# A change to a kernel

A Trainium2 kernel in raw Bass. Each change is traced through the code before it is run; then its result is given, and at the end why.

## The inputs

From the reference program:

~~~python
D_MODEL = 1024
BATCH = 1
SEQ = 2048
DEPTH = 2
MIX_WIDTH = D_MODEL
POOL_WINDOWS = (2, 4, 8, 16)
POOL_WIDTH = MIX_WIDTH // 2
POOL_GROUP = POOL_WIDTH // len(POOL_WINDOWS)
HGRN_WIDTH = MIX_WIDTH - POOL_WIDTH
HGRN_EXPAND = 128
HGRN_HEADS = HGRN_WIDTH // HGRN_EXPAND
HGRN_HEAD_I = HGRN_WIDTH // HGRN_HEADS
HGRN_FDIM = HGRN_HEADS * HGRN_EXPAND
HGRN_CHUNK = 64
EVEN_IN = POOL_WIDTH + 2 * HGRN_FDIM + HGRN_WIDTH + MIX_WIDTH
RWKV_HEAD = 64
RWKV_HEADS = MIX_WIDTH // RWKV_HEAD
DECAY_LORA = 64
ICL_LORA = 64
VALUE_LORA = 32
N_EVEN = (DEPTH + 1) // 2
N_ODD = DEPTH // 2
NORM_EPS = 1e-6
LNX_EPS = 64e-5
F32 = jnp.float32
kernel_name = "hybrid_pool_hgrn2_rwkv7_adaln"
_drawn_inputs = setup_inputs
def setup_inputs(seed: int = 0) -> dict:
    key = jax.random.key(seed)
    ks = iter(jax.random.split(key, 32))
    def nrm(shape, scale):
        return scale * jax.random.normal(next(ks), shape, F32)
    D, W = D_MODEL, MIX_WIDTH
    return {
        "x": nrm((BATCH, SEQ, D), 1.0),
        "c": nrm((BATCH, D), 1.0),
        "ada_w": nrm((DEPTH, D, 3 * D), D ** -0.5),
        "ada_b": nrm((DEPTH, 3 * D), 0.01),
        "pre_g": 1.0 + nrm((DEPTH, D), 0.05),
        "post_g": 1.0 + nrm((DEPTH, D), 0.05),
        "ev_w_in": nrm((N_EVEN, D, EVEN_IN), D ** -0.5),
        "ev_w_out": nrm((N_EVEN, W, D), W ** -0.5),
        "pool_w": nrm((N_EVEN, len(POOL_WINDOWS), POOL_GROUP, POOL_GROUP), POOL_GROUP ** -0.5),
        "pool_scale": 1.0 + nrm((N_EVEN, POOL_WIDTH), 0.1),
        "hgrn_lb_logits": nrm((N_EVEN, HGRN_FDIM), 0.5),
        "hgrn_onorm_g": 1.0 + nrm((N_EVEN, HGRN_WIDTH), 0.05),
        "rw_mu": jax.random.uniform(next(ks), (N_ODD, 6, D), F32),
        "rw_w_rkvz": nrm((N_ODD, 4, D, W), D ** -0.5),
        "rw_w0": jax.random.uniform(next(ks), (N_ODD, W), F32, -5.0, 0.0),
        "rw_w1": nrm((N_ODD, D, DECAY_LORA), D ** -0.5),
        "rw_w2": nrm((N_ODD, DECAY_LORA, W), 0.1 * DECAY_LORA ** -0.5),
        "rw_a0": nrm((N_ODD, W), 0.1),
        "rw_a1": nrm((N_ODD, D, ICL_LORA), D ** -0.5),
        "rw_a2": nrm((N_ODD, ICL_LORA, W), 0.1 * ICL_LORA ** -0.5),
        "rw_k_k": 0.85 + nrm((N_ODD, W), 0.05),
        "rw_k_a": 1.0 + nrm((N_ODD, W), 0.05),
        "rw_r_k": nrm((N_ODD, RWKV_HEADS, RWKV_HEAD), 0.1),
        "rw_lnx_g": 1.0 + nrm((N_ODD, W), 0.05),
        "rw_lnx_b": nrm((N_ODD, W), 0.01),
        "rw_w_out": nrm((N_ODD, W, D), W ** -0.5),
        "rw_v0": nrm((N_ODD - 1, W), 0.1),
        "rw_v1": nrm((N_ODD - 1, D, VALUE_LORA), D ** -0.5),
        "rw_v2": nrm((N_ODD - 1, VALUE_LORA, W), 0.1 * VALUE_LORA ** -0.5),
    }
def setup_inputs(seed=0):
    import zlib
    import numpy as np
    out = dict(_drawn_inputs(seed))
    spreads = {}
    factors = {'ada_b': 2.941,
     'rw_w1': 7.691,
     'rw_w2': 8.0,
     'rw_a0': 2.972,
     'rw_lnx_g': 3.032,
     'rw_lnx_b': 8.0}
    for name, (base, spread) in spreads.items():
        noise = np.random.default_rng([zlib.crc32(name.encode()), seed]).standard_normal(out[name].shape)
        drawn = base * np.exp(spread * noise) if base else spread * noise
        out[name] = jnp.asarray(drawn.astype(out[name].dtype))
    for name, factor in factors.items():
        out[name] = (out[name] * factor).astype(out[name].dtype)
    return out
~~~

## The kernel

This version passes the check below. Parts that the changes do not touch are left out, as marked.

~~~python
from contextlib import ExitStack
import concourse.bass as bass
import concourse.mybir as mybir
from concourse.alu_op_type import AluOpType as ALU
ACT = mybir.ActivationFunctionType
F32 = mybir.dt.float32
I32 = mybir.dt.int32
U8 = mybir.dt.uint8
ds = bass.ds
P = 128
D = 1024
KC = D // P
SEQ = 2048
TB = 512
JT = TB // P
HG = 4
RP = 8
NP = 6
HC = 128
LEVELS = 7
# ... lines 21 to 36 stand in the diff
BANKM = [("lo", 0), ("rk", 0)] + [x for v in range(SEQ // TB * RP)
                                  for x in [("bk", v)] + ([("rk", v + 1)] if v + 1 < SEQ // TB * RP else [])
                                  + ([("lo", (v + 3) // RP)] if (v + 3) % RP == 0 and v + 3 < SEQ // TB * RP else [])] \
    + [("var", SEQ // TB * RP - 1)]
def turn(order, what, v):
    return order.index((what, v))
# ... lines 43 to 59 left out
NU = NB * RP
LORA_SLOT = 0
OUT1_ORDER = [2, 0, 1, 3, 4, 5, 6, 7]
def slot_uses():
    uses = [[x for b in range(NB) for x in ([("hg", b, g) for g in range(HG)] if s < NP else []) + [("o0", b)]]
            for s in range(SLOTS)]
    for v in range(NU):
        b, p = v // RP, v % RP
        if p == 0:
            uses[0].append(("lo", b))
        for i, m in enumerate("krvz"):
            uses[i].append((m, v))
        for i, last in ((0, 2), (1, 2), (2, 1), (3, 1)):
            if b and p == last:
                uses[i].append(("o", b - 1))
    for i in range(4):
        uses[i].append(("o", NB - 1))
# ... lines 77 to 89 left out
    def wait(self, n=None):
# ... lines 91 to 96 left out
def build(nc, io, n_blocks=SEQ // TB):
    ctx = ExitStack()
    with ctx:
        def sb(name, shape, dt=F32):
            return ctx.enter_context(nc.sbuf_tensor(name, shape, dt))
        bank = [ctx.enter_context(nc.psum_tensor(f"bank{i}", [P, 512], F32)) for i in range(8)]
        MS, XB, UZ, YB = bank[4], bank[5], bank[6], bank[7]
        OB = bank[5]
        LV = [bank[6], bank[7]]
        IV = [bank[2], bank[3]]
# ... lines 107 to 120 left out
        ident64 = sb("ident64", [P, 64])
        cent64 = sb("cent64", [P, 64])
        umask = sb("umask", [P, 32], U8)
        r_Q = sb("r_Q", [P, 2, NCH * 64])
        ident = sb("ident", [P, 128])
# ... lines 126 to 142 left out
        h_uf, h_uq, h_vT, h_ugp, h_ugh = ([hview(TB) for _ in range(2)] for _ in range(5))
        h_U = [hview(16 + TB) for _ in range(2)]
        h_sq, h_sgp, h_e1, h_en, h_l2, h_k, h_cum = (hview(TB) for _ in range(7))
        h_D = [hview(TB) for _ in range(2)]
        h_Z = [hview(TB) for _ in range(2)]
        h_sc, h_ec, h_kd, h_kdT, h_pp, h_sqo, h_rn = (hview(TB) for _ in range(7))
# ... lines 149 to 175 left out
        r_AR = [rview(1024) for _ in range(2)]
        r_BK, r_BKt = rview(1024), rview(1024)
        r_Gs = [rview(2048) for _ in range(2)]
        r_VT = rview(TB)
        r_U, r_xs, r_pm = rview(64), rview(64), rview(64)
        xy_at = rpos[0]
        r_X = rview(TB)
        r_Y = [rview(TB) for _ in range(2)]
        r_bv = [rview(TB) for _ in range(2)]
        r_y, r_yd = rview(TB), rview(TB)
        r_z = [rview(TB) for _ in range(2)]
        r_sw, r_cs, r_av, r_k, r_v, r_r, r_ta, r_tb, r_km = (rview(TB) for _ in range(9))
        r_zs = r_pv = r_tb
        r_kn = r_k
        r_ec = [rview(NCH) for _ in range(2)]
# ... lines 191 to 203 left out
        m_ge = wring[:, 4, 512:640]
        m_le = wring[:, 4, 640:768]
        names = """su_rows su_post su_iota su_tr su_param su_csig su_cond su_lbe su_acc su_accd su_mm
        su_done passed own_dve own_act own_pool r_load h1 h1_save n_std n_xn n_tr n_ev_act n_ev_dve w2_in pw_in
        pw_free hp_ready hp_ev h_sig h_gate h_sp h_en h_enc h_l2 h_lsu h_k h_cum h_ec h_dif h_e h_z h_lv h_lvc h_dk h_ek
# ... lines 209 to 215 stand in the diff
        x_pre = [ctx.enter_context(nc.semaphore(f"x_pre{j}")) for j in range(JT)]
        x_out = [ctx.enter_context(nc.semaphore(f"x_out{j}")) for j in range(JT)]
        r_save = [ctx.enter_context(nc.semaphore(f"r_save{j}")) for j in range(JT)]
        w_in = [ctx.enter_context(nc.semaphore(f"w_in{s}")) for s in range(SLOTS)]
        w_used = [ctx.enter_context(nc.semaphore(f"w_used{s}")) for s in range(SLOTS)]
# ... lines 221 to 238 left out
        def gs_at(c, h):
            return ((2 * (c // 4) + h) * 4 + c % 4) * P
        def first(t, m):
            return t.rearrange("p (a x m) -> p a x m", x=2, m=m)[:, :, 0, :]
        def second(t, m):
            return t.rearrange("p (a x m) -> p a x m", x=2, m=m)[:, :, 1, :]
        def packed(t, m):
            return t.rearrange("p (a m) -> p a m", m=m)
        def half_of(h):
            return slice(64 * h, 64 * h + 64)
        @block.sync
        def _(sp):
            n_rows = 0
            for src, at, dst in (
# ... lines 253 to 263 left out
                sp.dma_start(dst[at:at + src.shape[0], :], src).then_inc(S["su_rows"], 16)
                n_rows += 1
            assert n_rows == 14
            for i in range(2 * KC):
# ... lines 268 to 270 left out
                if i % KC == 0:
                    if i:
                        sp.wait_ge(S["su_accd"], 1)
                    sp.dma_start(postb[i // KC], io["post_g"][i // KC:i // KC + 1, :].to_broadcast([P, D])).then_inc(S["su_post"], 16)
                    sp.dma_start(gpost[i // KC], io["ada_b"][i // KC:i // KC + 1, 2 * D:3 * D].to_broadcast([P, D])).then_inc(S["su_post"], 16)
# ... lines 276 to 388 left out
        def _(pe):
            pe.wait_ge(S["su_iota"], 6)
            pe.wait_ge(S["su_rows"], 14 * 16)
            pe.transpose(MS[:, 0:N_A], rowsA[0:N_A, :], ident[0:N_A, 0:N_A]).then_inc(S["su_tr"], 1)
            pe.transpose(XB[:, 0:N_B], rowsB[0:N_B, :], ident[0:N_B, 0:N_B]).then_inc(S["su_tr"], 1)
# ... lines 394 to 434 left out
            def hgrn_mix(b, g):
# ... lines 436 to 451 left out
                for n in range(LEVELS + 1):
# ... lines 453 to 456 left out
                    for c in range(JT):
                        cc = slice(c * HC, (c + 1) * HC)
# ... lines 459 to 465 left out
                pe.matmul(MS[:, :], poolw[:, :], h_pp, start=True, stop=True).then_inc(S["h_po"], 1)
# ... lines 467 to 469 left out
                for c in range(JT):
                    cc = slice(c * HC, (c + 1) * HC)
# ... lines 472 to 477 left out
                for c in range(JT):
                    cc = slice(c * HC, (c + 1) * HC)
# ... lines 480 to 486 left out
                    pe.matmul(MS[:, 0:HC], h_kdT[:, cc], h_vT[q][:, cc], start=True, stop=True).then_inc(S["h_sz"], 1)
# ... lines 488 to 490 left out
                pe.matmul(MS[:, :], ones[:, :], h_sqo, start=True, stop=True).then_inc(S["h_ss"], 1)
# ... lines 492 to 499 left out
            def out_proj(b, l, early=True):
                if l == 0:
                    pe.wait_ge(S["h_y"], 1 + (b + 1) * HG)
                else:
                    pe.wait_ge(S["r_done"], 1 + (b + 1) * RP)
# ... lines 505 to 523 left out
            def lora_down(B):
# ... lines 525 to 527 left out
                pe.wait_ge(S["ms_free"], turn(BANKM, "lo", B))
                w = wring[:, LORA_SLOT, :].rearrange("p (k e) -> p k e", k=KC)
                for k in range(KC):
                    pe.matmul(MS[0:64, :], w[:, k, 0:64], xmv[2][:, k, :], start=(k == 0), stop=(k == KC - 1))
                    mm = pe.matmul(MS[64:128, :], w[:, k, 64:128], xmv[3][:, k, :], start=(k == 0), stop=(k == KC - 1))
                mm.then_inc(S["ms_ready"], 1)
            def project(v, m, n0, n1):
                w = wring[:, m, :].rearrange("p (k e) -> p k e", k=KC)
                for k in range(n0, n1):
                    if k == 0:
                        if m == PROJ_Z:
                            pe.wait_ge(S["b1_free"], turn(BANK1, "z", v))
                        else:
                            pe.wait_ge(S["b0_free"], turn(BANK0, "krv"[m], v))
                        pe.wait_ge(w_in[m], (use(m, "krvz"[m], v) + 1) * 16)
                    if v % RP == 0:
                        pe.wait_ge(S["mx"], mix_at(v // RP, MIX_K + m) + k + 1)
                    mm = pe.matmul(bank[1 if m == PROJ_Z else 0][:, :], w[:, k, :], xmv[MIX_OF[m]][:, k, :],
                                   start=(k == 0), stop=(k == KC - 1))
                if n1 == KC:
                    mm.then_inc(S["b1_ready"] if m == PROJ_Z else S["b0_ready"], 1)
            def lora_up(v, i):
# ... lines 550 to 552 left out
                pe.wait_ge(S["b1_free"], turn(BANK1, "wa"[i], v))
                r = half_of(i)
                pe.matmul(bank[1][:, :], w2a2[r, v % 2, :], lora[r, :], start=True, stop=True).then_inc(S["b1_ready"], 1)
            def key_sum(v):
                pe.wait_ge(S["r_ksq"], v + 1)
                pe.wait_ge(S["b1_free"], turn(BANK1, "ks", v))
                pe.matmul(bank[1][:, :], blk[:, :], r_ta, start=True, stop=True).then_inc(S["b1_ready"], 1)
            def bonus_sum(v):
                pe.wait_ge(S["r_rk"], v + 1)
                pe.wait_ge(S["ms_free"], turn(BANKM, "rk", v))
                pe.matmul(MS[:, :], blk[:, :], r_ta, start=True, stop=True).then_inc(S["ms_ready"], 1)
            def variance(v):
                pe.wait_ge(S["y_sb"], v + 1)
                if v == NU - 1:
                    pe.wait_ge(S["ms_free"], turn(BANKM, "var", v))
                    pe.matmul(MS[:, :], blk[:, :], r_yd, start=True, stop=True).then_inc(S["ms_ready"], 1)
                else:
                    pe.wait_ge(S["b1_free"], turn(BANK1, "var", v))
                    pe.matmul(bank[1][:, :], blk[:, :], r_yd, start=True, stop=True).then_inc(S["b1_ready"], 1)
            def turn_values(v):
                pe.wait_ge(S["b0_free"], turn(BANK0, "v", v) + 1)
                for c in range(NCH):
                    for h in range(2):
                        r = half_of(h)
# ... lines 577 to 592 stand in the diff
                pe.wait_ge(S["bkt"], v)
                pe.wait_ge(S["ixy"], v * 2 * LV_INV)
                for c in range(NCH):
                    for h in range(2):
                        r = half_of(h)
                        mm = pe.matmul(SCORES[2 * (c // 4) + h][:, c % 4 * P:(c % 4 + 1) * P], r_BK[r, c * P:(c + 1) * P],
                                       r_AR[v % 2][r, c * P:(c + 1) * P], start=True, stop=True)
                        if c % 4 == 3:
# ... lines 601 to 640 stand in the diff
                    else:
                        e = 4 * len(EARLY_K[1])
                        out_early(n_blocks - 1, 1, e * (3 * c + gap) // (3 * NCH), e * (3 * c + gap + 1) // (3 * NCH))
# ... lines 644 to 650 stand in the diff
                    pe.wait_ge(S["bkt"], v + 1)
                    pe.wait_ge(S["ms_free"], turn(BANKM, "bk", v) + 1)
                    pe.wait_ge(S["y_sb"], v)
                    if v + 1 < NU:
                        pe.wait_ge(S["sc_free"], (v + 1) * 4 + 2)
# ... lines 656 to 672 stand in the diff
                mm.then_inc(S["ch_yv"], 1)
# ... lines 674 to 680 stand in the diff
                    mm = pe.matmul(YB[r, cc], r_U[s, :], G[s, g + 64:g + P], start=False, stop=True)
                mm.then_inc(S["y_ready"], 1)
                if c + 1 < NCH:
                    keys_values(c + 1)
                ahead(2)
            def quarter(v, x):
                if v < 0:
                    invert(0, INV_CUT[6 * x], INV_CUT[6 * x + 6])
# ... lines 689 to 691 left out
            def period(v):
                inv, pre = v + 1 < NU, v + 2 < NU
                if v < 0:
                    project(0, PROJ_V, 0, KC)
                    bonus_sum(0)
# ... lines 697 to 705 stand in the diff
                        pe.wait_ge(S["ms_free"], turn(BANKM, "bk", v) + 1)
                        pe.wait_ge(S["v_tok"], v + 1)
                        pe.wait_ge(S["bkt"], v + 1)
                        pe.wait_ge(S["y_sb"], v)
# ... lines 710 to 720 stand in the diff
                        variance(v - 1)
                    if inv:
                        bonus_sum(v + 1)
                        project(v + 1, PROJ_V, 5, 6)
                        scores(v + 1)
                        project(v + 1, PROJ_V, 6, KC)
                if not inv:
                    pe.wait_ge(S["b0_free"], turn(BANK0, "v", v) + 1)
                    pe.wait_ge(S["b1_free"], turn(BANK1, "var", v - 1) + 1)
                quarter(v, 0)
                if pre:
                    lora_up(v + 2, 0)
                    project(v + 2, PROJ_K, 0, KC)
                    lora_up(v + 2, 1)
                quarter(v, 1)
                if pre:
                    key_sum(v + 2)
                    project(v + 2, PROJ_R, 0, KC)
                quarter(v, 2)
                if inv:
                    project(v + 1, PROJ_Z, 0, KC)
                else:
                    pe.wait_ge(S["r_done"], 1 + v)
# ... lines 744 to 760 left out
            project(0, PROJ_K, 0, KC)
            lora_up(0, 1)
            key_sum(0)
            project(0, PROJ_R, 0, KC)
# ... lines 765 to 769 left out
        def _(act):
            own = Own(act, S["own_act"])
            act.wait_ge(S["su_tr"], 2)
            act.copy(PA[:, :], MS[:, 0:N_A]).then_inc(S["su_param"], 1)
            act.copy(PB[:, :], XB[:, 0:N_B]).then_inc(S["su_param"], 1)
# ... lines 775 to 803 left out
            def hgrn_evac(b, g, i):
# ... lines 805 to 810 left out
                act.copy(dst, bank[(NP * q + i) % 4][:, :]).then_inc(S["hp_ev"], 1)
# ... lines 812 to 842 left out
            def hgrn_act(b, g):
# ... lines 844 to 864 left out
                act.copy(h_kdT, MS[:, :]).then_inc(S["h_kdT"], 1)
# ... lines 866 to 874 left out
            def out_squares(b, l, gi):
                n0 = (l * n_blocks + b) * 8
                for j in GROUPS[gi]:
                    for n in (2 * j, 2 * j + 1):
                        act.wait_ge(S["op_ready"], n0 + n + 1)
# ... lines 880 to 897 left out
            def lora_act(B):
                act.wait_ge(S["ms_ready"], turn(BANKM, "lo", B) + 1)
                act.nop().then_inc(w_used[LORA_SLOT], 1)
                act.activation(lora[0:64, :], MS[0:64, :], ACT.Tanh).then_inc(S["lo_r"], 1)
                own(act.copy(lora[64:128, :], MS[64:128, :]))
                own.wait()
                act.nop().then_inc(S["lo_r"], 1)
                act.nop().then_inc(S["ms_free"], 1)
            def mix(B, kind, k0=0, k1=KC):
                for k in range(k0, k1):
                    if k == 0:
# ... lines 909 to 911 left out
                        if kind in (MIX_K, MIX_R):
                            act.wait_ge(S["ms_ready"], turn(BANKM, "lo", B) + 1)
                        elif B:
                            m = {MIX_W: "k", MIX_A: "r", MIX_V: "v", MIX_Z: "z"}[kind]
                            if m == "z":
                                act.wait_ge(S["b1_ready"], turn(BANK1, m, B * RP - 1) + 1)
                            else:
                                act.wait_ge(S["b0_ready"], turn(BANK0, m, B * RP - 1) + 1)
                    c = MIX_MU[kind] * KC + k
                    act.mul(xmv[MIX_TO[kind]][:, k, :], h_in[:, k, 1:1 + TB], omu[:, c:c + 1]).then_inc(S["mx_a"], 1)
            def project_evac(v, m):
                if m == PROJ_Z:
                    act.wait_ge(S["b1_ready"], turn(BANK1, "z", v) + 1)
                    act.nop().then_inc(w_used[m], 1)
                    act.wait_ge(S["r_done"], v)
                    act.copy(r_z[v % 2], bank[1][:, :]).then_inc(S["b1_free"], 1)
                    return
                act.wait_ge(S["b0_ready"], turn(BANK0, "krv"[m], v) + 1)
                act.nop().then_inc(w_used[m], 1)
                act.wait_ge(S["v_tr" if m == PROJ_V else "r_arbk"], v)
                act.copy((r_k, r_r, r_v)[m], bank[0][:, :]).then_inc(S["b0_free"], 1)
            def key_squares(v):
                act.wait_ge(S["b0_free"], turn(BANK0, "k", v) + 1)
                if v:
                    act.wait_ge(S["ms_ready"], turn(BANKM, "rk", v - 1) + 1)
                act.activation(r_ta, r_k, ACT.Square, scale=PB[:, v % RP + ROWS_B["k_k"]:v % RP + ROWS_B["k_k"] + 1]).then_inc(S["r_ksq"], 1)
            def lora_evac(v, i):
                act.wait_ge(S["b1_ready"], turn(BANK1, "wa"[i], v) + 1)
# ... lines 940 to 944 left out
            def gate(v):
                act.wait_ge(S["b1_free"], turn(BANK1, "z", v) + 1)
                act.wait_ge(S["r_arbk"], min(v + 2, NU))
                act.activation(r_zs, r_z[v % 2], ACT.Sigmoid).then_inc(S["r_sig"], 1)
            def y_copy(v):
                act.wait_ge(S["y_ready"], (v + 1) * NCH)
                act.wait_ge(S["r_done"], 1 + v)
                act.copy(r_y, YB[:, :])
                act.activation(r_yd, YB[:, :], ACT.Square).then_inc(S["y_sb"], 1)
            def turned(v):
                act.wait_ge(S["v_tr"], v + 1)
                act.copy(r_VT, XB[:, :]).then_inc(S["v_tok"], 1)
                act.wait_ge(S["ms_ready"], turn(BANKM, "bk", v) + 1)
                act.copy(r_BKt[:, 0:512], MS[:, :]).then_inc(S["ms_free"], 1)
# ... lines 959 to 970 stand in the diff
                        act.copy(xy[:, :, 256 * g:256 * g + 256].rearrange("p z (a x m) -> p z a x m", x=2, m=m)[:, :, :, 0, :],
                                 IV[g][:, 128:384].rearrange("p (z a m) -> p z a m", z=2, m=m)).then_inc(S["ixy"], 1)
                    else:
                        act.copy(second(r_Y[v % 2][:, 256 * g:256 * g + 256], m), packed(IV[g][:, 256:384], m))\
                            .then_inc(S["ixy"], 1)
            def quarter_act(v, x):
                if v < 0:
                    inverse_copies(0, INV_CUT[6 * x], INV_CUT[6 * x + 6])
                    return
                for c in range(2 * x, 2 * x + 2):
                    if c == 0:
                        act.wait_ge(S["r_arbk"], v + 1)
                    act.wait_ge(S["ch_m"], v * NCH + c)
                    act.mul(r_pm, Mall[:, v % RP, :], r_ec[v % 2][:, c:c + 1]).then_inc(S["ch_pm"], 1)
                    if v + 1 < NU:
                        inverse_copies(v + 1, INV_CUT[3 * c], INV_CUT[3 * c + 3])
            def period_act(v):
                inv, pre = v + 1 < NU, v + 2 < NU
                B = (v + 3) // RP
                first, second_ = v + 3 == B * RP and B < n_blocks, v + 2 == B * RP and 0 < B < n_blocks
# ... lines 991 to 1002 left out
                if v >= 1:
                    act.wait_ge(S["b1_ready"], turn(BANK1, "var", v - 1) + 1)
                    act.copy(r_yd, bank[1][:, :]).then_inc(S["b1_free"], 1)
                if inv:
                    project_evac(v + 1, PROJ_V)
# ... lines 1008 to 1022 left out
                if v >= 1:
                    act.wait_ge(S["b1_free"], turn(BANK1, "var", v - 1) + 1)
                    own(act.activation(r_yd, r_yd, ACT.Ln, bias=eps_lnx, scale=1.0 / RC))
# ... lines 1026 to 1028 left out
                if first:
# ... lines 1030 to 1036 left out
                if v >= 1:
                    act.activation(r_yd, r_yd, ACT.Exp, scale=-0.5).then_inc(S["r_var"], 1)
                if first:
                    mix(B, MIX_A)
                quarter_act(v, 3)
                if inv:
                    project_evac(v + 1, PROJ_Z)
                if first:
# ... lines 1045 to 1099 left out
            act.wait_ge(S["ms_ready"], turn(BANKM, "var", NU - 1) + 1)
            own(act.activation(r_yd, MS[:, :], ACT.Ln, bias=eps_lnx, scale=1.0 / RC))
            own.wait()
            act.nop().then_inc(S["ms_free"], 1)
            act.activation(r_yd, r_yd, ACT.Exp, scale=-0.5).then_inc(S["r_var"], 1)
# ... lines 1105 to 1109 left out
        def _(dve):
            own = Own(dve, S["own_dve"])
            V = dve
            def step(ins):
# ... lines 1114 to 1127 left out
            V.tensor_scalar(ident[:, :], m_x, 0.0, None, ALU.is_equal).then_inc(S["su_iota"], 3)
# ... lines 1129 to 1201 left out
            for sem in [S["hp_ev"], S["h_y"], S["h_pooled"], S["pw_free"], S["r_done"], S["w2_free"]] + w_used:
# ... lines 1203 to 1234 left out
            def hgrn_decays(b, g):
# ... lines 1236 to 1240 left out
                V.wait_ge(S["h_rst"], 1)
# ... lines 1242 to 1249 left out
            def hgrn(b, g):
# ... lines 1251 to 1258 left out
                def scores(n):
# ... lines 1260 to 1262 left out
                    if n == 0:
                        V.tensor_tensor(sc, lv, ident[:, None, :].to_broadcast([P, JT, HC]), ALU.mult).then_inc(S["h_lvc"], 1)
# ... lines 1265 to 1292 left out
                V.tensor_tensor(dv, cv, cv[:, :, HC - 1:HC].to_broadcast([P, JT, HC]), ALU.subtract).then_inc(S["h_dk"], 1)
# ... lines 1294 to 1311 left out
                for c in range(JT):
                    V.wait_ge(S["h_sz"], U * JT + c + 1)
                    V.wait_ge(S["h_s"], U * (JT + 1) + c + 1)
                    V.scalar_tensor_tensor(out=Scur[:, :], in0=Scur[:, :], scalar=h_ec[:, c * HC + HC - 1:c * HC + HC],
                                           in1=MS[:, 0:HC], op0=ALU.mult, op1=ALU.add).then_inc(S["h_s"], 1)
# ... lines 1317 to 1322 left out
            def residual(b, l, gi):
# ... lines 1324 to 1326 left out
                for j in range(j0, j1):
# ... lines 1328 to 1331 left out
                    for h in range(2):
# ... lines 1333 to 1336 left out
                        step(V.scalar_tensor_tensor(out=t, in0=bank[n][:, :], scalar=stat[:, 1, 8 + j:9 + j], in1=gpost[l][:, hh],
# ... lines 1338 to 1352 left out
            def cv(t):
                return t.rearrange("p (c t) -> p c t", t=RC)
            def rwkv_scan(v):
                V.wait_ge(S["b1_free"], turn(BANK1, "w", v) + 1)
                step(V.tensor_tensor_scan(r_cs, reset64[:, :], r_sw, 0.0, ALU.mult, ALU.add))
                V.tensor_tensor(r_sw, r_cs, r_sw, ALU.subtract).then_inc(S["r_scan"], 1)
            def rwkv_key(v):
                V.wait_ge(S["b1_free"], turn(BANK1, "a", v) + 1)
                V.wait_ge(S["b0_free"], turn(BANK0, "k", v) + 1)
                step(V.tensor_scalar(r_km, r_av, par("k_a", v), omka[:, v % RP:v % RP + 1], ALU.mult, ALU.add))
                own(V.tensor_tensor(r_km, r_km, r_k, ALU.mult))
                V.wait_ge(S["b1_ready"], turn(BANK1, "ks", v) + 1)
# ... lines 1365 to 1368 left out
            def rwkv_rates(v):
                V.wait_ge(S["r_rs"], v + 1)
                step(V.scalar_tensor_tensor(out=r_kn, in0=r_k, scalar=par("k_k", v), in1=r_tb, op0=ALU.mult, op1=ALU.mult))
                V.nop().then_inc(S["k_used"], 1)
                own(V.tensor_tensor(r_av, r_kn, r_av, ALU.mult))
                V.wait_ge(S["b0_free"], turn(BANK0, "r", v) + 1)
                V.scalar_tensor_tensor(out=r_ta, in0=r_r, scalar=par("r_k", v), in1=r_km, op0=ALU.mult, op1=ALU.mult)\
                    .then_inc(S["r_rk"], 1)
            def rwkv_operands(v):
                V.wait_ge(S["r_dec"], v + 1)
                if v:
                    V.wait_ge(S["ms_ready"], turn(BANKM, "bk", v - 1) + 1)
                    V.wait_ge(S["bk_tr"], v)
                ar, bk = (t.rearrange("p (c x t) -> p c x t", x=2, t=RC) for t in (r_AR[v % 2], r_BK))
                own.wait()
                own(V.tensor_copy(r_ec[v % 2][:, :, None], cv(r_cs)[:, :, RC - 1:RC]))
                own(V.scalar_tensor_tensor(out=ar[:, :, 0, :], in0=cv(r_kn), scalar=-1.0, in1=cv(r_sw), op0=ALU.mult, op1=ALU.mult))
                own(V.tensor_tensor(ar[:, :, 1, :], cv(r_r), cv(r_cs), ALU.mult))
                for h in range(2):
                    r = half_of(h)
                    own(V.tensor_tensor(bk[r, :, h, :], cv(r_km)[r], cv(r_pv)[r], ALU.mult))
                    own(V.tensor_tensor(bk[r, :, 1 - h, :], cv(r_av)[r], cv(r_pv)[r], ALU.mult))
                own.wait()
                V.nop().then_inc(S["r_arbk"], 1)
            def rwkv_masks(v):
                G, Y = r_Gs[v % 2], r_Y[v % 2]
                if v > 1:
                    V.wait_ge(S["y_ready"], (v - 1) * NCH)
                for i in range(4):
                    V.wait_ge(S["sc_ready"], v * 4 + i + 1)
                    V.tensor_tensor(G[:, i * 512:(i + 1) * 512].rearrange("p (n e) -> p n e", e=P),
                                    SCORES[i][:, :].rearrange("p (n e) -> p n e", e=P),
                                    gmask[:, None, :].to_broadcast([P, 4, P]), ALU.mult).then_inc(S["sc_free"], 1)
                V.wait_ge(S["x_set"], v + 1)
# ... lines 1403 to 1434 stand in the diff
                    V.tensor_copy(r_xs, XB[:, 0:64]).then_inc(S["ch_xs"], 1)
                    ahead(c, 0)
                    V.wait_ge(S["ch_u"], v * NCH + c + 1)
                    V.tensor_copy(r_U, XB[:, 64:128]).then_inc(S["ch_us"], 1)
                    ahead(c, 1)
                    V.wait_ge(S["ch_z"], v * NCH + c + 1)
                    V.wait_ge(S["ch_pm"], v * NCH + c + 1)
                    V.scalar_tensor_tensor(out=M, in0=UZ[:, 0:64], scalar=r_ec[v % 2][:, c:c + 1],
                                           in1=r_pm, op0=ALU.mult, op1=ALU.add).then_inc(S["ch_m"], 1)
                    ahead(c, 2)
            def rwkv_gate(v):
                V.wait_ge(S["r_sig"], v + 1)
                own(V.tensor_tensor(r_z[v % 2], r_z[v % 2], r_zs, ALU.mult))
            def rwkv_finish(v):
                V.wait_ge(S["r_var"], v + 1)
                step(V.scalar_tensor_tensor(out=r_y, in0=r_y, scalar=par("lnx_g", v), in1=r_yd, op0=ALU.mult, op1=ALU.mult))
                step(V.scalar_tensor_tensor(out=r_y, in0=r_y, scalar=par("lnx_b", v), in1=r_bv[v % 2], op0=ALU.add, op1=ALU.add))
                V.tensor_tensor(yTv[:, v % RP, :], r_y, r_z[v % 2], ALU.mult).then_inc(S["r_done"], 1)
            def rwkv_bonus(v):
                V.wait_ge(S["ms_ready"], turn(BANKM, "rk", v) + 1)
                V.wait_ge(S["b0_free"], turn(BANK0, "v", v) + 1)
                V.tensor_tensor(r_bv[v % 2], MS[:, :], r_v, ALU.mult).then_inc(S["ms_free"], 1)
            def rwkv_period(v):
                inv, pre = v + 1 < NU, v + 2 < NU
                B = (v + 3) // RP
                first, second_ = v + 3 == B * RP and B < n_blocks, v + 2 == B * RP and 0 < B < n_blocks
                third = v + 1 == (v + 1) // RP * RP and 0 < v + 1 < NU
                if inv:
# ... lines 1463 to 1470 left out
                if inv:
# ... lines 1472 to 1482 left out
                if first:
# ... lines 1484 to 1491 left out
                if inv:
                    rwkv_bonus(v + 1)
                if first:
# ... lines 1495 to 1541 left out
        def _(gp):
            own = Own(gp, S["own_pool"])
            gp.iota(i_s, [[0, 128]], base=0, channel_multiplier=1).then_inc(S["su_iota"], 1)
            gp.iota(i_t, [[1, 128]], base=0, channel_multiplier=0).then_inc(S["su_iota"], 1)
            gp.iota(i_r, [[1, TB]], base=0, channel_multiplier=0).then_inc(S["su_iota"], 1)
            def windows(b, gg, q):
# ... lines 1548 to 1550 left out
                gp.wait_ge(S["h_pooled"], 1 + U)
                gp.wait_ge(S["hp_ev"], 1 + U * NP + PROJ_U + 1)
                own(gp.tensor_copy(uu[:, 0:16], halo[:, g:g + 1, :]))
                own.wait()
                own(gp.tensor_copy(halo[:, g:g + 1, :], uu[:, TB:TB + 16]))
                src = uu
                for w in range(HG):
                    o = 1 << w
                    lo = 2 * o - 1
                    ins = gp.tensor_tensor(ws[:, w, lo:528], src[:, lo:528], src[:, lo - o:528 - o], ALU.add)
# ... lines 1561 to 1563 left out
                gp.nop().then_inc(S["h_win"], 1)
                own.restart()
            own(gp.memset(reset128, 1.0))
            own.wait()
            gp.memset(reset128.rearrange("p (c t) -> p c t", t=HC)[:, :, 0:1], 0.0).then_inc(S["h_rst"], 1)
            for b in range(n_blocks):
                if b:
                    gp.wait_ge(S["h_y"], 1 + b * HG)
                for j in range(JT):
                    gp.dma_start(xm[:, XP + j * D:XP + (j + 1) * D], x_v[b:b + 1][0][:, j, :]).then_inc(x_pre[j], 16)
                for gg in range(HG // 2):
                    for q in range(2):
                        windows(b, gg, q)
            gp.wait_ge(S["h1_save"], n_blocks * 16)
# ... lines 1578 to 1584 stand in the diff
                for t in (r_X, r_Y[v % 2]):
                    own(gp.tensor_copy(t.rearrange("p (c e) -> p c e", e=64), ident64[:, None, :].to_broadcast([P, NCH, 64])))
# ... lines 1587 to 1593 stand in the diff
_INS = ["x", "c", "ada_w", "ada_b", "pre_g", "post_g", "ev_w_in", "ev_w_out", "pool_w", "pool_scale", "hgrn_lb_logits",
        "hgrn_onorm_g", "rw_mu", "rw_w_rkvz", "rw_w0", "rw_w1", "rw_w2", "rw_a0", "rw_a1", "rw_a2", "rw_k_k", "rw_k_a",
        "rw_r_k", "rw_lnx_g", "rw_lnx_b", "rw_w_out"]
def kernel(**inputs):
    import numpy as _np
# ... lines 1599 to 1611 left out
~~~

## The check

Each version is built for the chip and then run in the instruction-level simulator with its race detector on. The run must end, and the outputs must be finite and agree with the reference within bounds. A version can fail by a data race, a semaphore race, a deadlock, NaN or inf, wrong values, a read of memory that it has not written, or a refusal by the build. The simulator fills memory that was never written with NaN and refuses most reads of bytes that still belong to an earlier tile. The race detector takes semaphore waits and drains, with what follows from them, as order. Queue order serves between TensorE's matmuls and transposes, except in the row-tile case below; on another engine it does not order a compute instruction's write after an earlier compute instruction's read, whatever the distance. It also counts as data races, when nothing orders them, two engines on one PSUM bank and 32-partition quadrant, reads included; two matmuls from different row tiles of one tiling mode into one bank and quadrant; and two Pool instructions in which different Q7 cores both read or both write the same 16 partitions, the cores being counted from each operand's start partition. A wait on an engine's compute instruction covers its earlier compute instructions. Most reads of SBUF or PSUM bytes last written under another tensor's name are refused, padding included.

## Change 1, to the kernel above

~~~diff
--- before.py
+++ after.py
@@ -21,16 +21,27 @@
 RC = 64
 NCH = TB // RC
 LV_INV = 5
-INV_PARTS = 6 * LV_INV
+INV_PARTS = 4 * LV_INV
 ARENA = 19760
 GROUPS = [(0, 1), (2,), (3,)]
 EARLY_K = [[0, 1, 2, 4, 5, 6], [0, 1, 2, 3, 4, 5, 6]]
 PROJ_K, PROJ_R, PROJ_V, PROJ_Z = range(4)
-QUARTER_INV = [[2, 1, 2, 1, 2, 0], [2, 1, 2, 1, 2, 0], [2, 1, 1, 1, 2, 0], [2, 1, 1, 1, 2, 0]]
+QUARTER_INV = [[1, 0, 1, 0, 2, 1], [1, 0, 2, 1, 0, 1], [2, 1, 0, 1, 0, 2], [1, 0, 1, 0, 1, 1]]
 INV_CUT = [0]
 for _n in sum(QUARTER_INV, []):
     INV_CUT.append(INV_CUT[-1] + _n)
 assert INV_CUT[-1] == INV_PARTS
+def inverse_part(n):
+    if n == 0:
+        return 0, 0
+    k, i = 1 + (n - 1) // 4, (n - 1) % 4
+    return k, i + (k == LV_INV and i == 2)
+COPY_CUT = [[] for _ in range(3 * NCH)]
+for _x in range(3 * NCH):
+    for _n in range(INV_CUT[_x], INV_CUT[_x + 1]):
+        if inverse_part(_n)[1] == 0:
+            COPY_CUT[_x].append((inverse_part(_n)[0], 0))
+            COPY_CUT[_x if _x % 6 == 5 else _x + 1].append((inverse_part(_n)[0], 1))
 BANK0 = [(m, v) for v in range(SEQ // TB * RP) for m in "krv"]
 BANK1 = [x for v in range(SEQ // TB * RP) for x in ([("var", v - 3)] if v >= 3 else []) + [("w", v), ("a", v), ("ks", v)]
          + ([("z", v - 1)] if v else [])] + [(m, SEQ // TB * RP - i) for m, i in (("var", 3), ("z", 1), ("var", 2))]
@@ -209,7 +220,7 @@
         h_kd h_kt h_kdT h_qd h_win h_pp h_po h_pooled h_s h_sz h_o h_osq h_ss h_rn h_y op_ready op_std ob
         mx_a mx lo_in lo_r b0_ready b0_free b1_ready b1_free ms_ready ms_free w2_free
         r_ksq r_tbm r_rs r_scan r_dec k_used r_rk r_arbk v_tr v_tok bk_tr bkt sc_ready sc_free
-        h_rst x_set q_set y0 iq_ready iq ixy_ready ixy ch_x ch_xs ch_yv ch_u ch_us ch_z ch_m ch_pm y_ready y_sb r_sig r_var r_done""".split()
+        h_rst x_set q_set y0 iq_ready iqo_ready iq ixy_ready ixo_ready ixy ch_x ch_xs ch_yv ch_u ch_us ch_z ch_m ch_pm y_ready y_sb r_sig r_var r_done""".split()
         S = {n: ctx.enter_context(nc.semaphore(n)) for n in names}
         su_ada = [ctx.enter_context(nc.semaphore(f"su_ada{i}")) for i in range(4)]
         x_in = [ctx.enter_context(nc.semaphore(f"x_in{j}")) for j in range(JT)]
@@ -577,16 +588,17 @@
                         mm = pe.matmul(XB[r, c * RC:(c + 1) * RC], r_v[r, c * RC:(c + 1) * RC], cent64[r, :],
                                        start=True, stop=True)
                 mm.then_inc(S["v_tr"], 1)
-            def turn_keys(v, x):
+            def turn_keys(v):
                 pe.wait_ge(S["r_arbk"], v + 1)
-                if x:
-                    pe.wait_ge(S["ch_m"], v * NCH)
-                else:
-                    pe.wait_ge(S["ms_free"], turn(BANKM, "bk", v))
-                for c in range(4):
-                    mm = pe.transpose((UZ if x else MS)[:, c * P:(c + 1) * P], r_BK[:, (4 * x + c) * P:(4 * x + c + 1) * P],
-                                      ident[:, :])
-                mm.then_inc(S["bk_tr"] if x else S["ms_ready"], 1)
+                pe.wait_ge(S["ms_free"], turn(BANKM, "bk", v))
+                pe.wait_ge(S["ch_m"], v * NCH)
+                for c in range(NCH):
+                    for h, x in ((0, 0), (1, 1), (0, 1), (1, 0)):
+                        r = half_of(h)
+                        mm = pe.matmul((UZ if h else MS)[half_of(x), c * RC:(c + 1) * RC],
+                                       r_BK[r, c * P + 64 * x:c * P + 64 * x + 64], ident64[r, :], start=True, stop=True)
+                        if c == NCH - 1 and h != x:
+                            mm.then_inc(S["bk_tr"] if h else S["ms_ready"], 1)
             def scores(v):
                 pe.wait_ge(S["r_arbk"], v + 1)
                 pe.wait_ge(S["v_tok"], v)
@@ -601,40 +613,81 @@
                             mm.then_inc(S["sc_ready"], 1)
             def invert(v, n0, n1):
                 G, Y = r_Gs[v % 2], r_Y[v % 2]
+                def tile(c, h):
+                    return half_of(1 - h), half_of(h if c >= 4 else 1 - h), slice(c * 64, c * 64 + 64), c % 4 * 32
+                def start_of(c, h, k):
+                    p, q, cc, at = tile(c, h)
+                    return pe.matmul(packed(IV[c // 4][q if k else p, at:at + 32], 1 << k), G[p, gs_at(c, h):gs_at(c, h) + 64],
+                                     first(X[p, cc] if k else ident64[p, :], 1 << k), start=True, stop=True)
+                def columns(c, h, k):
+                    p, q, cc, at = tile(c, h)
+                    return pe.matmul(packed(IV[c // 4][p, 128 + at:160 + at], 1 << k), Y[q, cc], first(r_Q[q, k % 2, cc], 1 << k),
+                                     start=True, stop=True)
+                def transposes(c, h, k):
+                    p, q, cc, at = tile(c, h)
+                    return pe.matmul(packed(IV[c // 4][q, 256 + at:288 + at], 1 << k), r_Q[q, k % 2, cc], second(Y[q, cc], 1 << k),
+                                     start=True, stop=True)
+                X = r_X
                 for n in range(n0, n1):
-                    k, i = (0, n) if n < 2 else (1 + (n - 2) // 6, (n - 2) % 6)
-                    g = i if i < 2 else i % 2 if k == LV_INV else (i - 2) // 2
-                    m = 1 << k
-                    each = [(c, h, half_of(1 - h), slice(c * 64, c * 64 + 64), (c - 4 * g) * 32)
-                            for c in range(4 * g, 4 * g + 4) for h in range(2)]
-                    if i < 2:
+                    k, step = inverse_part(n)
+                    if step == 0:
                         if k == 0:
                             pe.wait_ge(S["sc_free"], v * 4 + 4)
                         elif k == 1:
-                            pe.wait_ge(S["iq"], v * 12 + g + 1)
+                            pe.wait_ge(S["iq"], v * 12 + 2)
                         else:
-                            pe.wait_ge(S["ixy"], v * 10 + 2 * (k - 2) + g + 1)
-                        for c, h, r, cc, at in each:
-                            mm = pe.matmul(packed(IV[g][r, at:at + 32], m), G[r, gs_at(c, h):gs_at(c, h) + 64],
-                                           first(r_X[r, cc] if k else ident64[r, :], m), start=True, stop=True)
-                        mm.then_inc(S["iq_ready"], 1)
-                        continue
-                    pe.wait_ge(S["iq"], v * 12 + 2 * k + g + 1)
-                    if i % 2 == 0 and k < LV_INV:
+                            pe.wait_ge(S["ixy"], v * 10 + 2 * (k - 2) + 2)
+                        for c in range(4):
+                            for h in range(2):
+                                mm = start_of(c, h, k)
+                                if c == 3:
+                                    mm.then_inc(S["iq_ready"], 1)
+                            for h in range(2):
+                                mm = start_of(c + 4, h, k)
+                                if c == 3 and k != 1:
+                                    mm.then_inc(S["iqo_ready"], 1)
+                            if k == 1:
+                                for h in range(2):
+                                    p, q, cc, at = tile(c + 4, h)
+                                    mm = pe.matmul(IV[1][q, 256 + at:288 + at], ident64[p, :],
+                                                   second(G[p, gs_at(c + 4, h):gs_at(c + 4, h) + 64], 1), start=True, stop=True)
+                                    if c == 3:
+                                        mm.then_inc(S["iqo_ready"], 1)
+                    elif step == 1:
+                        pe.wait_ge(S["iq"], v * 12 + 2 * k + 1)
                         if k == 1:
-                            pe.wait_ge(S["y0"], v + 1)
-                        for c, h, r, cc, at in each:
-                            pe.matmul(packed(IV[g][r, 128 + at:160 + at], m), Y[r, cc], first(r_Q[r, k % 2, cc], m),
-                                      start=True, stop=True)
+                            pe.wait_ge(S["y0"], 2 * v + 1)
+                        for c in range(4):
+                            for h in range(2):
+                                mm = transposes(c, h, k)
+                                if k == LV_INV and c == 3:
+                                    mm.then_inc(S["ixy_ready"], 1)
+                    elif step == 2:
+                        pe.wait_ge(S["iq"], v * 12 + 2 * k + 2)
+                        if k == 1:
+                            pe.wait_ge(S["y0"], 2 * v + 2)
+                        for c in range(4):
+                            for h in range(2):
+                                mm = columns(c, h, k)
+                                if c == 3:
+                                    mm.then_inc(S["ixy_ready"], 1)
+                            for h in range(2):
+                                mm = columns(c + 4, h, k)
+                                if c == 3:
+                                    mm.then_inc(S["ixo_ready"], 1)
                     else:
-                        for c, h, r, cc, at in each:
-                            mm = pe.matmul(packed(IV[g][r, 256 + at:288 + at], m), r_Q[r, k % 2, cc], second(Y[r, cc], m),
-                                           start=True, stop=True)
-                        mm.then_inc(S["ixy_ready"], 1)
+                        pe.wait_ge(S["iq"], v * 12 + 2 * k + 2)
+                        for c in range(4, 8):
+                            for h in range(2):
+                                mm = transposes(c, h, k)
+                                if c == 7:
+                                    mm.then_inc(S["ixy_ready"], 1)
             def chunk(v, c):
                 G, AR, Y, M = r_Gs[v % 2], r_AR[v % 2], r_Y[v % 2], Mall[:, v % RP, :]
                 heads = [(h, half_of(h), half_of(1 - h), gs_at(c, h)) for h in range(2)]
                 cc = slice(c * RC, (c + 1) * RC)
+                def at(c, h):
+                    return half_of(h if c >= 4 else 1 - h)
                 def ahead(gap):
                     if v + 1 < NU:
                         invert(v + 1, INV_CUT[3 * c + gap], INV_CUT[3 * c + gap + 1])
@@ -644,7 +697,7 @@
                 def keys_values(c):
                     for h in range(2):
                         r, g = half_of(h), gs_at(c, h)
-                        pe.matmul(XB[half_of(1 - h), 0:64], G[r, g:g + 64], r_VT[r, c * RC:(c + 1) * RC], start=True, stop=False)
+                        pe.matmul(XB[at(c, h), 0:64], G[r, g:g + 64], r_VT[r, c * RC:(c + 1) * RC], start=True, stop=False)
                 if c == 0:
                     pe.wait_ge(S["ixy"], (v + 1) * 2 * LV_INV)
                     pe.wait_ge(S["v_tok"], v + 1)
@@ -656,17 +709,17 @@
                     keys_values(0)
                 pe.wait_ge(S["ch_m"], v * NCH + c)
                 for h, r, s, g in heads:
-                    mm = pe.matmul(XB[s, 0:64], AR[r, c * P:c * P + 64], M[r, :], start=False, stop=True)
+                    mm = pe.matmul(XB[at(c, h), 0:64], AR[r, c * P:c * P + 64], M[r, :], start=False, stop=True)
                 mm.then_inc(S["ch_x"], 1)
                 pe.wait_ge(S["y_ready"], v * NCH + c)
                 for h, r, s, g in heads:
                     pe.matmul(YB[r, cc], M[r, :], AR[r, c * P + 64:(c + 1) * P], start=True, stop=False)
                 for h, r, s, g in heads:
-                    pe.matmul(UZ[r, 0:64], r_BKt[r, c * P + 64 * h:c * P + 64 * h + 64], r_VT[r, cc], start=True, stop=False)
+                    pe.matmul(UZ[r, 0:64], r_BKt[r, 512 * h + c * RC:512 * h + (c + 1) * RC], r_VT[r, cc], start=True, stop=False)
                 ahead(0)
                 pe.wait_ge(S["ch_xs"], v * NCH + c + 1)
                 for h, r, s, g in heads:
-                    mm = pe.matmul(XB[s, 64:128], Y[s, cc], r_xs[s, :], start=True, stop=True)
+                    mm = pe.matmul(XB[s, 64:128], Y[at(c, h), cc], r_xs[at(c, h), :], start=True, stop=True)
                 mm.then_inc(S["ch_u"], 1)
                 for h, r, s, g in heads:
                     mm = pe.matmul(YB[r, cc], r_VT[r, cc], G[r, g + 64:g + P], start=False, stop=False)
@@ -674,7 +727,7 @@
                 ahead(1)
                 pe.wait_ge(S["ch_us"], v * NCH + c + 1)
                 for h, r, s, g in heads:
-                    mm = pe.matmul(UZ[r, 0:64], r_BKt[s, c * P + 64 * h:c * P + 64 * h + 64], r_U[s, :], start=False, stop=True)
+                    mm = pe.matmul(UZ[r, 0:64], r_BKt[s, 512 * h + c * RC:512 * h + (c + 1) * RC], r_U[s, :], start=False, stop=True)
                 mm.then_inc(S["ch_z"], 1)
                 pe.wait_ge(S["ch_yv"], v * NCH + c + 1)
                 for h, r, s, g in heads:
@@ -697,9 +750,8 @@
                     scores(0)
                 else:
                     turn_values(v)
-                    turn_keys(v, 0)
+                    turn_keys(v)
                     if v > RP and v % RP == 1:
-                        turn_keys(v, 1)
                         pe.wait_ge(S["b0_free"], turn(BANK0, "v", v + 1))
                         pe.wait_ge(S["b1_free"], turn(BANK1, "var", v - 1))
                         pe.wait_ge(S["ixy"], (v + 1) * 2 * LV_INV)
@@ -710,11 +762,7 @@
                         out_proj(v // RP - 1, 1, early=False)
                         pe.wait_ge(S["ob"], 8 * n_blocks + 8 * (v // RP - 1) + 2)
                     if inv:
-                        project(v + 1, PROJ_V, 0, 3)
-                    if not (v > RP and v % RP == 1):
-                        turn_keys(v, 1)
-                    if inv:
-                        project(v + 1, PROJ_V, 3, 5)
+                        project(v + 1, PROJ_V, 0, 5)
                     if v > RP and v % RP == 1:
                         pe.wait_ge(S["ob"], 8 * n_blocks + 8 * (v // RP))
                     if v:
@@ -959,12 +1007,14 @@
                 act.wait_ge(S["bk_tr"], v + 1)
                 act.copy(r_BKt[:, 512:1024], UZ[:, :]).then_inc(S["bkt"], 1)
             def inverse_copies(v, n0, n1):
-                for n in range(max(n0, 2), n1):
-                    k, i = 1 + (n - 2) // 6, (n - 2) % 6
-                    if k < LV_INV and i not in (3, 5) or k == LV_INV and i < 2:
+                for n in range(n0, n1):
+                    k, step = inverse_part(n)
+                    if step < 2 and not (step == 1 and k == LV_INV):
                         continue
-                    g, m = (i - 2) // 2 if k < LV_INV else i % 2, 1 << k
-                    act.wait_ge(S["ixy_ready"], v * 2 * LV_INV + 2 * (k - 1) + g + 1)
+                    g, m = step // 3, 1 << k
+                    act.wait_ge(S["ixy_ready"], 4 * (v * LV_INV + k - 1) + 2 * g + 2)
+                    if g:
+                        act.wait_ge(S["ixo_ready"], 2 * (v * (LV_INV - 1) + min(k, LV_INV - 1)))
                     if k < LV_INV:
                         t = TB * (1 + v % 2) + m
                         xy = arena[:, xy_at:xy_at + 2 * t].rearrange("p (z t) -> p z t", z=2)
@@ -1403,32 +1453,32 @@
                 V.wait_ge(S["sc_free"], v * 4 + 4)
                 for h in range(2):
                     s = half_of(1 - h)
-                    y = Y[s, :].rearrange("p (a c x z) -> p a c x z", a=2, c=4, z=2)[:, :, :, :, 1]
-                    n = G[s, :].rearrange("p (a h c x z) -> p a h c x z", a=2, h=2, c=4, z=2)[:, :, h, :, 0:32, 1]
-                    for a in range(2):
-                        own(V.copy_predicated(y[:, a], umask[s, None, :].to_broadcast([64, 4, 32]), n[:, a]))
+                    y = Y[s, 0:256].rearrange("p (c x z) -> p c x z", c=4, z=2)[:, :, :, 1]
+                    n = G[s, :].rearrange("p (a h c x z) -> p a h c x z", a=2, h=2, c=4, z=2)[:, 0, h, :, 0:32, 1]
+                    own(V.copy_predicated(y, umask[s, None, :].to_broadcast([64, 4, 32]), n))
                 own.wait()
                 V.nop().then_inc(S["y0"], 1)
-            def rwkv_inverse(v, n0, n1):
-                for n in range(n0, n1):
-                    k, g = (0, n) if n < 2 else (1 + (n - 2) // 6, (n - 2) % 6)
-                    if g > 1:
-                        continue
+            def rwkv_inverse(v, copies):
+                for k, g in copies:
                     m = 1 << k
                     dst = r_Q[:, k % 2, :] if k else r_X
-                    V.wait_ge(S["iq_ready"], v * 12 + 2 * k + g + 1)
+                    V.wait_ge(S["iqo_ready"] if g else S["iq_ready"], 2 * (v * (LV_INV + 1) + k + 1))
                     if k:
                         V.wait_ge(S["q_set"], v * LV_INV + max(k - 2, 0))
                     V.copy_predicated(first(dst[:, 256 * g:256 * g + 256], m).rearrange("p (c a) m -> p c a m", c=4),
                                       first(smask[:, k, :], m)[:, None].to_broadcast([P, 4, 32 // m, m]),
                                       packed(IV[g][:, 0:128], m).rearrange("p (c a) m -> p c a m", c=4)).then_inc(S["iq"], 1)
+                    if k == 1 and g:
+                        V.copy_predicated(second(r_Y[v % 2][:, 256:512], 1).rearrange("p (c a) m -> p c (a m)", c=4),
+                                          umask[:, None, :].to_broadcast([P, 4, 32]),
+                                          IV[1][:, 256:384].rearrange("p (c x) -> p c x", c=4)).then_inc(S["y0"], 1)
             def rwkv_quarter(v, x):
                 if v < 0:
-                    rwkv_inverse(0, INV_CUT[6 * x], INV_CUT[6 * x + 6])
+                    rwkv_inverse(0, sum(COPY_CUT[6 * x:6 * x + 6], []))
                     return
                 def ahead(c, gap):
                     if v + 1 < NU:
-                        rwkv_inverse(v + 1, INV_CUT[3 * c + gap], INV_CUT[3 * c + gap + 1])
+                        rwkv_inverse(v + 1, COPY_CUT[3 * c + gap])
                 M = Mall[:, v % RP, :]
                 for c in range(2 * x, 2 * x + 2):
                     V.wait_ge(S["ch_x"], v * NCH + c + 1)
@@ -1578,7 +1628,8 @@
             for j in range(JT):
                 gp.wait_ge(r_save[j], n_blocks * 16)
             for v in range(NU):
-                gp.wait_ge(S["iq_ready"], v * 12)
+                gp.wait_ge(S["iq_ready"], 2 * v * (LV_INV + 1))
+                gp.wait_ge(S["iqo_ready"], 2 * v * (LV_INV + 1))
                 gp.wait_ge(S["ixy"], v * 2 * LV_INV)
                 if v > 1:
                     gp.wait_ge(S["y_ready"], (v - 1) * NCH)
@@ -1587,7 +1638,8 @@
                 own.wait()
                 gp.nop().then_inc(S["x_set"], 1)
                 for k in range(1, LV_INV + 1):
-                    gp.wait_ge(S["ixy_ready"], v * 2 * LV_INV + 2 * k)
+                    gp.wait_ge(S["ixy_ready"], 4 * (v * LV_INV + k))
+                    gp.wait_ge(S["ixo_ready"], 2 * (v * (LV_INV - 1) + min(k, LV_INV - 1)))
                     gp.tensor_copy(r_Q[:, k % 2, :].rearrange("p (c e) -> p c e", e=64),
                                    ident64[:, None, :].to_broadcast([P, NCH, 64])).then_inc(S["q_set"], 1)
             own.restart()
~~~

### Trace

1. Hunks in diff order.
- Constants: `INV_PARTS` becomes 20, with a new `QUARTER_INV`, `inverse_part` and `COPY_CUT`.
- Names: semaphores `iqo_ready` and `ixo_ready` are added.
- `turn_keys`: one call; 64-row matmuls into MS (h=0) and UZ (h=1).
- `invert`: four steps per level over IV[0]=bank 2 and IV[1]=bank 3, with new partition halves for c>=4.
- `chunk`: XB, Y and r_xs halves go through `at`; r_BKt is indexed `512*h + c*RC`.
- `period`: the second key turn goes and V projects 0..5 at once.
- ACT `inverse_copies`, DVE `rwkv_masks`, `rwkv_inverse`, `rwkv_quarter` and the Pool waits get new counts.

2. Cuts. The quarter sums are 5+5+6+4 = 20 = `INV_PARTS`, so the assert holds. `inverse_part` gives n=0 → (0,0); n=1..4 → (1,0),(1,1),(1,2),(1,3); n=17,18,19 → (5,0),(5,1),(5,3). Level 5 has no step 2. By gap x: n0 in 0, n1 in 2, n2 and n3 in 4, n4 in 5, n5 in 6, n6 and n7 in 8, n8 in 9, n14 and n15 in 17, n16 in 18, n19 in 23.

3. Can `iq_ready` be miscounted? Step 0 increments twice (c==3, both h) on each of 6 levels, so 12 per v. DVE waits `2 * (v * 6 + k + 1)`: 2 at v=0,k=0 and 12 at k=5. `iqo_ready` gets 2 per level, coming from the G-turning matmuls at k=1. The counts agree with DVE, and with Pool's `2 * v * 6`.

4. `ixy_ready`: levels 1..4 give 2 (columns, c=3) plus 2 (transposes, c=7). Level 5 gives 2 in step 1 plus 2 in step 3. ACT waits 4*(5v+k-1)+2 for g=0 and +4 for g=1, and `g = step // 3` is 0 for steps 1 and 2. `ixo_ready` gets 2 on levels 1..4, so 8 per v, matching `2 * (v * 4 + min(k, 4))`. These close.

5. `turn_keys`: does MS receive two row tiles? h=0 reads rows 0-63 only and writes both halves of MS; h=1 reads rows 64-127 and writes only UZ. At c=7, (0,1) raises `ms_ready` and (1,0) raises `bk_tr`, each the last writer of its bank. Earlier UZ use is covered by `pe.wait_ge(S["ch_m"], v * NCH)`, earlier MS use by `ms_free`. In r_BKt, head h sits at 512h+64c, with x=0 on the lower half and x=1 on the upper. `bk[r, :, h, :]` holds km, so head h's km lands on half h, which is r in `UZ[r] ... r_BKt[r, 512*h...]`. Consistent.

6. `chunk`, XB. For c<4, `at` is s, as before. For c=4, keys_values and AR go row r → XB[r, 0:64]; then Y[r], r_xs[r] go row r → XB[s, 64:128]. Quadrant s thus gets row s and then row r, with `ch_xs` between them, and that wait covers `ch_x`. At the next keys_values, row s writes XB[s], after `pe.wait_ge(S["ch_us"], ...)`, which covers `ch_u`. At c=3→4 the row of the last write and of the next one is the same. This place is ordered.

7. `invert`, bank 2. For c<4, `tile` gives p=q, so every product goes row p → partitions p. One row tile per half of bank 2; nothing to order.

8. `invert`, bank 3. For c>=4, p=half(1-h) and q=half(h), so:
- `start_of`, k=0: row p → p. k>=1: row p → q.
- k=1 G turn: `ident64[p, :]` → IV[1][q], row p → q.
- `columns`: Y[q], r_Q[q] → IV[1][p], row q → p.
- `transposes`: r_Q[q], Y[q] → IV[1][q], row q → q.
Each half of bank 3 therefore meets both row tiles over time. Which switches have a wait?

9. Switch k=0 start (same half) to k=1 start (crossed): `iq` >= 12v+2 comes from the DVE copy that waited `iqo_ready`. Ordered. Switch from transposes of level k-1 to the crossed start of level k: `ixy` >= 10v+2(k-2)+2 comes from the ACT copy that waited `ixy_ready` of the transposes. Ordered. At level 5, step 0 to step 3 goes through `iq` 12v+12. Ordered.

10. Switch from columns (step 2) to transposes (step 3) at levels 1..4. Step 2 waits `iq` >= 12v+2k+2, then issues columns with `ixo_ready` increments. Step 3 waits `iq` >= 12v+2k+2, the identical count, already met. TensorE never waits on `ixo_ready`; only ACT and Pool do.

11. Run by hand, v=-1. `quarter(-1, 0)` calls `invert(0, 0, 5)`, so n=3 (k=1, step 2) is followed directly by n=4 (k=1, step 3). The last matmul of n=3 is `columns(7, 1, 1)`: p=0-63, q=64-127, at=96, so rows 64-127 write bank 3, partitions 0-63, columns 224-255. The first of n=4 is `transposes(4, 0, 1)`: q=0-63, at=0, so rows 0-63 write bank 3, partitions 0-63, columns 256-287. The only instruction between is the satisfied wait `iq` >= 4. Both have K=64 and M=64, one tiling mode. The Trainium skill's PSUM page says two TensorE writes from different row tiles of one mode into one bank and quadrant collide (error 1004, or silently wrong sums when narrow), and that software must synchronise them. Disjoint columns do not help.

12. Does another wait cover the steady case? v>=0, n3 in gap 4 (chunk 1, gap 1), n4 in gap 5. Between them PE waits `ch_us`, which follows `ch_u`, issued before `ahead(1)`, and `ch_yv`, incremented by PE before `ahead(1)`. Neither comes after the columns. ACT's copy after `ixo_ready` reaches PE only through `ixy`, a later `ch_pm`/`ch_m` pair or another of ACT's later increments, none of them between n3 and n4. The same pair is open there too. The existing `ch_yv` self-wait before YB changes row tile is the kind of order missing here.

13. Remaining places. ACT reads bank 2 for g=0 after `ixy_ready`+2 while PE writes bank 3: separate banks. In `rwkv_inverse` the k=1,g=1 copy reads IV[1][256:384]; PE's next bank 3 write is step 2, behind `y0` >= 2v+2. `y0` is raised once by the masks and once here, so 2 per v. For v=0 DVE handles level 0 and then level 1; PE's k=1 step 0 needs `iq` 2, which `COPY_CUT` supplies by gap 1. No cycle appears. The new operands are PSUM outputs of TensorE and copies on DVE with uint8 masks; legal as printed.

14. Weighing. Counts, layouts and waits elsewhere close. The columns-to-transposes switch in bank 3 has no order on any schedule, and is first met in the prologue at v=-1, before any output. The forecast is a data race on PSUM bank 3 between two row tiles.

Verdict before the run: it fails with a data race (chance of passing: 7 in 100).

### Result

The version failed with a data race.

~~~text
PsumBankConflict: PSUM bank conflict (core 0): PE WRITE(bank3) and the earlier PE WRITE(bank3) both use PSUM bank 3, partitions 0-31, and nothing orders them: the earlier instruction is PE instruction #2626 and engine PE is only synchronized with PE instructions through #2602. PSUM collision: two Tensor Engine matmuls from different row tiles (stationary operands at SBUF partitions 64 and 0, tiling mode 64x64) write the same PSUM bank quadrant (partitions 0-63 and 0-63) without ordering. The PE array runs different row tiles of one tiling mode concurrently; on trn2 this is NRT error 1004 (PSUM_COLLISION) at 4 or more fp32 columns per matmul and silently wrong sums at 1-2 columns.
Prior Instruction I-4506 :  PE Matmult out=[dt.float32@bank3_set+224:[[512, 64], [1, 32]]] in=[dt.float32@r_Q_set+66496:[[1024, 64], [4, 16], [1, 2]], dt.float32@arena_set+1274496:[[19760, 64], [1, 64]]] start_tensor_calc=True stop_tensor_calc=True tile_size=(64, 64) tile_position=(64, 0)  update:S[ixo_ready]++1
Current Instruction I-4508 :  PE Matmult wait:S[iq]>=4 out=[dt.float32@bank3_set+256:[[512, 64], [1, 32]]] in=[dt.float32@arena_set+9666:[[19760, 64], [4, 16], [1, 2]], dt.float32@r_Q_set+768:[[1024, 64], [1, 64]]] start_tensor_calc=True stop_tensor_calc=True tile_size=(64, 64) tile_position=(0, 0) 
~~~

## Trying a fix

Step 10 of the trace, traced by hand in step 11, found this fault. PE #2626 (I-4508, `S[iq]>=4`, rows 0-63, `bank3_set+256`) follows I-4506 (rows 64-127, `bank3_set+224`, `S[ixo_ready]++1`) with nothing between them. Step 3 must wait on `ixo_ready`.

~~~diff
--- before.py
+++ after.py
@@ -678,4 +678,5 @@
                     else:
                         pe.wait_ge(S["iq"], v * 12 + 2 * k + 2)
+                        pe.wait_ge(S["ixo_ready"], 2 * (v * (LV_INV - 1) + min(k, LV_INV - 1)))
                         for c in range(4, 8):
                             for h in range(2):
~~~

The columns of level k bring `ixo_ready` to 2 * (4v + k), so TensorE finishes both row tiles before the transposes start. Level 5 has no columns; `min` keeps its count at 8v + 8, already reached, and `iq` orders its switch. The awaited increments precede the wait in the same queue, so it adds no deadlock. The remaining risk is a second fault in the reworked `turn_keys`, `chunk` or mask copies that this early one hid. Chance of passing: 84 in 100.

The patched version passed the check.

The pass bears out the missing order between `columns` and `transposes` in bank 3; the patched version was not run on a chip. "PE #2626 (I-4508" is false: #2626 is the earlier instruction, I-4506. The patch cures the fault. It gives up the overlap of the two products; at level 5 its wait is already met. The printed code shows no other place to mend.

## Why change 1 failed

The rule is on the Trainium skill's PSUM page: different row tiles of one tiling mode may not write one bank and quadrant unordered, disjoint columns included.

Before the change, `invert` used one half, `half_of(1 - h)`, for both operand rows and output partitions, so each half of an IV bank met one row tile and queue order was enough.

A chip would be harmed: each matmul writes 32 fp32 columns, and the page reports error 1004 from 4 columns up (this kernel not run there).

The trace in hindsight. The forecast was right: step 10 found the repeated `iq` count, and step 11 decided it. The recount gives 5+5+6+4 = 20 parts, 12 `iq_ready`, 20 `ixy_ready` and 8 `ixo_ready` per v. The failing run did not test step 12, the same pair in the steady case, by itself; the code supports it, and the added wait covers that case too. The patched version leaves the key turns and XB of steps 5 and 6 and the `y0` waits of step 13 as the change made them. Its pass supports these closings for the simulator. The trace named no second fault, and none appeared.

To carry over. When a change lets matmuls of one tiling mode from both 64-row halves write one half of a PSUM bank, list every switch of row tile and require a wait that covers the last matmul before the switch, or an explicit drain; a count already met before that matmul orders nothing.
